# A change to a kernel

A Trainium2 kernel in Tile. Each change is traced through the code before it is run; then its result is given, and at the end why.

## The inputs

From the reference program:

~~~python
D_MODEL = 1024
BATCH = 1
SEQ = 512
DEPTH = 1
GRID_W = 64
WIN_H_MAX = 8
WIN_W = 16
ATTN_HEADS = 8
ATTN_HEAD_DIM = 64
ATTN_WIDTH = ATTN_HEADS * ATTN_HEAD_DIM
DN_HEADS = 4
DN_HEAD_DIM = 128
DN_WIDTH = DN_HEADS * DN_HEAD_DIM
DN_CONV = 5
DN_CHUNK = 64
D_MIX = ATTN_WIDTH + DN_WIDTH
IN_COLS = 3 * ATTN_WIDTH + 4 * DN_WIDTH + 4 * DN_HEADS
N_GROUPS = 8
EXPERTS_PER_GROUP = 8
N_EXPERTS = N_GROUPS * EXPERTS_PER_GROUP
TOP_K_IN_GROUP = 2
D_EXPERT = D_MODEL // 4
MOE_BLOCK = 256
EPS = 1e-6
ML_HEADS = 4
ML_HEAD_DIM = 256
ML_W = ML_HEADS * ML_HEAD_DIM
ML_CHUNK = 64
SC_W = D_MODEL
CONV_K = 3
SB_HEADS = 16
SB_HEAD_DIM = 64
SB_W = SB_HEADS * SB_HEAD_DIM
SB_BLOCK = 128
N_BRANCH = 3
D_FF = 4 * D_MODEL
SPLIT_SIZES = (ML_W, ML_W, ML_W, ML_W, ML_HEADS, ML_HEADS,
               SC_W, SC_W, SC_W,
               SB_W, SB_W, SB_W,
               D_MODEL, D_MODEL, D_MODEL)
N_IN = sum(SPLIT_SIZES)
_drawn_inputs = setup_inputs
def setup_inputs(seed=0):
    out = dict(first_inputs(seed))
    for name, value in second_inputs(seed + 1).items():
        if name != "x":
            out[name + "_2"] = value
    return out
def setup_inputs(seed=0):
    import zlib
    import numpy as np
    out = dict(_drawn_inputs(seed))
    spreads = {}
    factors = {'ln1_g': 2.751,
     'attn_q_norm_g': 3.846,
     'attn_k_norm_g': 4.367,
     'attn_out_norm_g': 11.996,
     'dn_out_norm_g': 5.118,
     'ln2_g': 3.954,
     'router_group_b': 6.877,
     'router_expert_b': 4.398,
     'ml_norm_g_2': 149.328,
     'norm_mlp_g_2': 10.296,
     'norm_final_g_2': 23.435,
     'conv_w_2': 2.881,
     'w_sc_proj_2': 2.892,
     'w_sb_proj_2': 4.328}
    for name, (base, spread) in spreads.items():
        noise = np.random.default_rng([zlib.crc32(name.encode()), seed]).standard_normal(out[name].shape)
        drawn = base * np.exp(spread * noise) if base else spread * noise
        out[name] = __import__('jax').numpy.asarray(drawn.astype(out[name].dtype))
    for name, factor in factors.items():
        out[name] = (out[name] * factor).astype(out[name].dtype)
    return out
~~~

## The kernel

This version passes the check below. Parts that the changes do not touch are left out, as marked.

~~~python
import math
from collections import deque
from contextlib import ExitStack
from itertools import chain
import concourse.bass as bass
import concourse.tile as tile
from concourse import mybir
from concourse._compat import with_exitstack
F32 = mybir.dt.float32
F32R = mybir.dt.float32r
BF16 = mybir.dt.bfloat16
I32 = mybir.dt.int32
U32 = mybir.dt.uint32
AF = mybir.ActivationFunctionType
OP = mybir.AluOpType
AX = mybir.AxisListType
PSUM = bass.MemoryType.PSUM
SEQ = 512
D = 1024
EPS = 1e-6
NEG = -1.0e30
def drain(g):
    for _ in g:
        pass
def together(*gens):
    live = list(gens)
    while live:
        live = [g for g in live if next(g, g) is not g]
def pad(dense, g):
# ... lines 30 to 34 left out
    drain(dense)
def merge(*gens):
    live = [[0.0, i, g, w] for i, (g, w) in enumerate(gens)]
# ... lines 38 to 50 left out
class Parts:
    def __init__(self, hi, lo):
        self.hl = (hi, lo)
    def __getitem__(self, i):
        p, a, k, t = i
        return self.hl[a][p, k, t]
class Kern:
    def __init__(self, ctx, tc, A, out, dbg):
        self.ctx, self.tc, self.nc, self.A, self.out, self.dbg = ctx, tc, tc.nc, A, out, dbg
        nc = tc.nc
        self.TE, self.VE, self.SE, self.GE, self.SY = nc.tensor, nc.vector, nc.scalar, nc.gpsimd, nc.sync
# ... lines 62 to 72 stand in the diff
            self.GE.dma_start(self.dbg[name], ap)
    def copy(self, o, i, eng=None):
        if eng is None:
# ... lines 76 to 79 left out
        elif eng == "g":
            self.GE.tensor_copy(o, i)
        else:
            self.SE.copy(o, i)
    def bcast_rows(self, src, n):
        return bass.AP(tensor=src.tensor, offset=src.offset, ap=[[0, 128], [1, n]])
    def add_load(self, ring, fn, kind="job"):
        self.specs.append((ring, fn, kind))
# ... lines 88 to 99 stand in the diff
            self.prefetch()
        return self.loaded[kind].popleft()
    def release(self, ring):
        self.free[ring] += 1
        self.prefetch()
    def ld_fm(self, src, c0, w=256):
# ... lines 106 to 108 left out
        self.add_load("A", f)
# ... lines 110 to 114 left out
    def add_job(self, view, kind, mm, last, parts=None):
# ... lines 116 to 122 left out
    def presplit(self, upto):
        while self.jsplit < min(upto, self.jlimit):
            j = self.jobs[self.jsplit]
            if j[3] != "second":
                self.cur_raw = self.get()
            ring, raw = self.cur_raw
            src = j[0](raw)
            if j[1] == "fm":
                hl = self.hlp.tile([128, 2, 8, 128], F32R, name="hl_fm", tag="hl")
            elif j[1] == "whole":
                hi, lo = hl = j[5]()
            elif j[1] == "tm":
                hl = self.hlp.tile([128, 2, 2, 512], F32R, name="hl_tm", tag="hl")
            else:
                hl = self.hlp.tile([128, 2, 8, 128], F32R, name="hl_nr", tag="hl")
            if j[1] == "nr":
                self.VE.tensor_copy(hl, self.zeros[:, None, None, :].to_broadcast([128, 2, 8, 128]))
                for (o, s) in src:
                    n = s.shape[2]
                    self.VE.tensor_copy(hl[:, 0, :, o:o + n], s)
                    self.VE.tensor_sub(hl[:, 1, :, o:o + n], s, hl[:, 0, :, o:o + n].bitcast(F32))
            else:
                if j[1] != "whole":
                    hi, lo = hl[:, 0], hl[:, 1]
                self.split(src, hi, lo)
            j[4] = hl
            if j[3] != "first":
                self.release(ring)
            self.jsplit += 1
    def run_jobs(self, n, look=2):
        for _ in range(n):
            self.presplit(self.jptr + 1 + look)
            j = self.jobs[self.jptr]
            self.jptr += 1
            yield from j[2](j[4])
            j[4] = None
# ... lines 159 to 162 left out
        ps = [pool.tile([128, 512], F32, name="acc", tag=tag) for _ in range(n)]
# ... lines 164 to 179 left out
    def tail(self):
        for look in (3, 5, 5, 5, 5, 2):
            yield from self.run_jobs(1, look)
# ... lines 183 to 192 left out
    def catch_up(self, all=True):
# ... lines 194 to 197 left out
        ps = self.pacc.tile([128, 512], F32, name="acc", tag=self.atag)
# ... lines 199 to 223 left out
    def tm(self, src, c0, evac, hsrc, rows=1024, r0=0, k0=0, close=True):
        st = {}
        nu = rows // 512
        for u in range(nu):
            self.ld_tm(src, r0 + u * 512, c0)
            for m in range(2):
                def view(raw, m=m):
                    return raw.rearrange("p (k c) -> p k c", k=4)[:, 2 * m:2 * m + 2, :]
                def mm(hl, u=u, m=m):
                    h = hsrc()
                    first, last = (u == 0 and m == 0), (u == nu - 1 and m == 1)
                    if first:
                        st["ps"] = [self.pacc.tile([128, 512], F32, name="acc", tag=self.atag)
                                    for _ in range(4)]
# ... lines 238 to 282 left out
        nc, A = self.nc, self.A
        cp = self.cp
        jp = tp.tile([128, 128], F32, name="jp")
        self.GE.iota(jp, pattern=[[1, 128]], base=0, channel_multiplier=-1,
                     allow_small_or_imprecise_dtypes=True)
        jq = tp.tile([128, 128], F32, name="jq")
        self.GE.iota(jq, pattern=[[1, 128]], base=-127, channel_multiplier=1,
                     allow_small_or_imprecise_dtypes=True)
# ... lines 291 to 329 left out
        ps = self.psm.tile([128, 128], F32, name="pvr", tag="ps")
# ... lines 331 to 336 left out
    def gain(self, pool, name, src):
        t = pool.tile([128, 1024], F32, name=name)
        self.SY.dma_start(t, self.bcast_rows(src, 1024))
        return t
    def rstd(self, pool, ss, n, scale, tag, bufs=1):
        t = pool.tile([128, n], F32, name="rs_" + tag, tag="rs_" + tag, bufs=bufs)
        self.VE.tensor_scalar(t, ss, scale, EPS, op0=OP.mult, op1=OP.add)
        self.GE.tensor_tensor(t, t, self.mhalf[:, :n], op=OP.pow)
        return t
    def norm_T(self, xsrc, gain, hl, pool, c0=0, c1=4, bufs=2):
        for c in range(c0, c1):
            drain(self.norm_block(xsrc(c), c, gain, hl, pool, bufs))
    def norm_block(self, x, c, gain, hl, pool, bufs=2):
# ... lines 350 to 352 left out
        rs = self.rstd(pool, ss, 1, 1.0 / D, "n", 4)
# ... lines 354 to 368 left out
    def front(self):
        tc, A = self.tc, self.A
# ... lines 371 to 377 left out
        dram = self.ctx.enter_context(tc.tile_pool(name="dram", bufs=1, space=bass.MemoryType.DRAM))
        self.yd = dram.tile([1024, 1024], F32, name="yd")
        self.hd = dram.tile([512, 1024], F32, name="hd")
# ... lines 381 to 401 left out
        self.tm(A["w_out"], 0, lambda c, ps: self.ev_out(c, 0, ps), lambda: self.yT)
        self.tm_whole(A["w_out"], 512, lambda c, ps: self.ev_out(c, 1, ps), lambda: self.yT,
                      lambda: Parts(fr.tile([128, 8, 512], F32R, name="whole0", tag="u1"),
# ... lines 405 to 414 stand in the diff
            self.SY.dma_start(row, A["ln1_g"].rearrange("(a b) -> a b", a=1))
            xs = []
            for c in range(4):
                xt = s0.tile([128, 1024], F32, name="x_in%d" % c)
                src = bass.AP(tensor=x.tensor, offset=x.offset + c * 16 * D, ap=[[64 * D, 8], [D, 16], [1, D]])
                (self.SE if c % 2 else self.SY).dma_start(xt, src)
                xs.append(xt)
            self.prefetch()
            self.consts(s0)
            g1 = [self.pacc.tile([128, 512], F32, name="g1", tag=self.atag) for _ in range(2)]
# ... lines 425 to 433 left out
        with tc.tile_pool(name="s1", bufs=1, reuse_waits="tile") as self.s1:
            drain(self.run_jobs(7))
# ... lines 436 to 440 left out
            drain(self.run_jobs(15))
            drain(prep)
            drain(self.run_jobs(4))
# ... lines 444 to 469 left out
        self.dump("yd", self.yTd.bitcast(F32).rearrange("p a k t -> p (a k t)"))
# ... lines 471 to 474 left out
        self.x1 = self.X1.__enter__().tile([128, 4, 1024], F32, name="x1")
        for c in range(4):
# ... lines 477 to 482 stand in the diff
        self.ring_pool["C"] = self.RC.__enter__()
        self.ring_pool["O"] = self.kp
        self.free["C"], self.free["O"] = 4, 1
        self.prefetch()
# ... lines 487 to 499 stand in the diff
        s = slice(nh * 512, nh * 512 + 512)
        self.VE.tensor_add(self.x1[:, c, s], ps, self.x1[:, c, s])
# ... lines 502 to 507 left out
    def ev_conv(self, j, ps):
        VE, SE = self.VE, self.SE
        raw = self.t2("cv_raw")
        VE.memset(raw[:, 0:2], 0.0)
        VE.memset(raw[:, 514:516], 0.0)
        SE.copy(self.perm(raw[:, 2:514]), ps.rearrange("p (b r i) -> p b r i", b=4, r=8))
# ... lines 514 to 523 left out
        self.SE.activation(th, ps, AF.Tanh, scale=0.5)
        self.VE.scalar_tensor_tensor(th, th, 1.0, ps, op0=OP.add, op1=OP.mult)
# ... lines 526 to 538 left out
    def na_bias(self):
        VE = self.VE
        with self.tc.tile_pool(name="nb", bufs=1, reuse_waits="tile") as nb:
# ... lines 542 to 569 left out
    def headnorm(self, ps, dst):
        s1, VE, SE = self.s1, self.VE, self.SE
# ... lines 572 to 576 left out
        VE.tensor_reduce(ss, v(sq), axis=AX.X, op=OP.add)
        rs = self.rstd(s1, ss, 8, 1.0 / 64, "hn", 2)
# ... lines 579 to 617 left out
        TE, VE, SE, na = self.TE, self.VE, self.SE, self.na
# ... lines 619 to 662 left out
    def na_out(self, cb, po, sm):
        TE, VE, SE, na = self.TE, self.VE, self.SE, self.na
        rc = na.tile([128, 8], F32, name="na_rc", tag="na_rc", bufs=2)
        VE.reciprocal(rc, sm)
        at = na.tile([128, 512], F32, name="na_at", tag="na_at", bufs=1)
# ... lines 668 to 671 left out
        SE.activation(sq, at, AF.Square, accum_out=ss)
        rs = self.rstd(na, ss, 1, 1.0 / 512, "na")
        VE.tensor_scalar(at, at, rs, None, op0=OP.mult)
        py = self.psm.tile([128, 4, 128], F32, name="na_py", tag="ps")
# ... lines 676 to 680 left out
    def dn_prep(self):
        TE, VE, SE, GE, dt, cs_, A = self.TE, self.VE, self.SE, self.GE, self.s1, self.cs, self.A
        tab = self.dtab
        names = ("g", "lbeta", "gc", "gtot", "rowA", "rowQ", "colB", "beta", "s1", "s2", "ks", "eg")
        T = self.T = {n: tab[:, i, :] for i, n in enumerate(names)}
# ... lines 686 to 698 left out
        VE.scalar_tensor_tensor(xx, xx, 0.0, xa, op0=OP.max, op1=OP.add)
# ... lines 700 to 748 left out
        self.GE.affine_select(dd, dd, pattern=[[0, 4], [sg, 128]], channel_multiplier=-sg, base=0,
                              compare_op=OP.is_gt if strict else OP.is_ge, fill=-1000.0)
        self.SE.activation(dd, dd, AF.Exp)
    def dn_tri(self):
        TE, VE, dt, cs_ = self.TE, self.VE, self.s1, self.cs
# ... lines 754 to 757 left out
        for c in range(4):
# ... lines 759 to 764 left out
            for d in range(2):
# ... lines 766 to 772 left out
                us = slice(u0, u0 + 4)
# ... lines 774 to 786 left out
    def dn_inv(self):
        TE, VE, SE, GE, dt = self.TE, self.VE, self.SE, self.GE, self.cs
        DG = dt.tile([128, 32, 32], F32, name="DG")
        VE.transpose(DG.rearrange("p a b -> p (a b)"), self.DGi.rearrange("p a b -> p (a b)"))
        X = dt.tile([128, 32, 32], F32, name="Xs")
# ... lines 792 to 803 left out
        P = u2[:, 3072:4096].rearrange("p (a b) -> p a b", a=32)
# ... lines 805 to 811 left out
        F, B = slice(0, 16), slice(16, 32)
# ... lines 813 to 825 left out
        def banks(name, n, a):
            t = [self.psm.tile([128, a, 512 // a], F32, name=name, tag="ps") for _ in range(min(n, 3))]
            if n == 4:
                t.append(self.psm.tile([128, a, 512 // a], F32, name=name, tag="nao", bufs=1))
            return t
        for us in (F, B):
# ... lines 832 to 841 left out
        for us in (F, B):
# ... lines 843 to 858 left out
        for half in range(2):
            us = slice(8 * half, 8 * half + 8)
# ... lines 861 to 868 left out
        for half in range(2):
            us = slice(8 * half, 8 * half + 8)
# ... lines 871 to 886 left out
    def dn_scan(self):
        TE, VE, SE, GE, ds, T = self.TE, self.VE, self.SE, self.GE, self.ds, self.T
# ... lines 889 to 896 left out
        us = lambda s, d: d * 16 + chunks[s][d] * 4
# ... lines 898 to 971 left out
    def dn_q(self, s, d, S, oacc, done, us, cols, chunks, bc):
        TE, VE, T = self.TE, self.VE, self.T
# ... lines 974 to 983 left out
    def dn_out(self, c, o):
        TE, VE, SE, ds = self.TE, self.VE, self.SE, self.ds
# ... lines 986 to 988 left out
        VE.tensor_reduce(ss, sq, axis=AX.X, op=OP.add)
        rs = self.rstd(ds, ss, 4, 1.0 / 128, "do")
# ... lines 991 to 1005 left out
                          else src.rearrange("o (p j) c -> p (o j c)", j=2))
    def moe_loads(self):
# ... lines 1008 to 1015 stand in the diff
            if left == 14:
                for c in range(4):
# ... lines 1018 to 1025 stand in the diff
        TE, VE, SE, GE, A, tc = self.TE, self.VE, self.SE, self.GE, self.A, self.tc
        self.rankE = mo.tile([128, 4, 64], F32, name="rankE")
        self.E = mo.tile([128, 2, 4, 64], F32, name="E")
# ... lines 1029 to 1032 left out
        self.more = mo.tile([128, 1], I32, name="more")
        self.slots = mo.tile([128, 2, 32], F32, name="slots")
        self.dest = mo.tile([128, 32], U32, name="dest")
# ... lines 1036 to 1038 left out
        self.G = {1: mo.tile([128, 1024], F32, name="G1")}
        GE.memset(self.G[1], 0.0)
        self.i512 = mo.tile([128, 512], F32, name="i512")
        GE.iota(self.i512, pattern=[[1, 512]], base=0, channel_multiplier=0, allow_small_or_imprecise_dtypes=True)
# ... lines 1043 to 1050 left out
        gtb = rt.tile([128, 128], BF16, name="gtb")
        VE.tensor_copy(gtb, self.ge)
        oneb = rt.tile([128, 1], BF16, name="oneb")
# ... lines 1054 to 1056 left out
        GE.iota(val, pattern=[[512, 2], [128, 4]], base=-1024, channel_multiplier=1, allow_small_or_imprecise_dtypes=True)
        lg = rt.tile([128, 4, 72], F32, name="lg")
        mx = mo.tile([128, 4, 8], F32, name="mx")
        ix = rt.tile([128, 4, 8], U32, name="ix")
        m2 = mo.tile([128, 4, 8], F32, name="m2")
# ... lines 1062 to 1068 stand in the diff
        i8 = rt.tile([128, 8], F32, name="i8")
        GE.iota(i8, pattern=[[8, 8]], base=0, channel_multiplier=0, allow_small_or_imprecise_dtypes=True)
        E = self.E
        pc = self.pacc.tile([128, 5, 64], F32, name="r_cum", tag=self.atag)
        rss = rt.tile([128, 4], F32, name="r_ss")
        rs = rt.tile([128, 4], F32, name="rs_r")
        hT = {}
        def length(c):
            sq = self.kp.tile([128, 1024], BF16, name="r_sq", tag="to", bufs=2)
            SE.activation(sq, self.x1[:, c, :], AF.Square, accum_out=rss[:, c:c + 1])
            VE.tensor_scalar(rs[:, c:c + 1], rss[:, c:c + 1], 1.0 / D, EPS, op0=OP.mult, op1=OP.add)
            GE.tensor_tensor(rs[:, c:c + 1], rs[:, c:c + 1], self.mhalf[:, 0:1], op=OP.pow)
# ... lines 1081 to 1092 left out
        def choose(c, pl):
            VE.scalar_tensor_tensor(lg[:, c, :], pl, rs[:, c:c + 1], rb, op0=OP.mult, op1=OP.add)
            yield
            VE.max(mx[:, c, :], lg[:, c, 0:8])
            yield
            VE.max_index(ix[:, c, :], mx[:, c, :], lg[:, c, 0:8])
            yield
            VE.tensor_scalar(gs[:, c:c + 1], ix[:, c, 0:1], 8.0, None, op0=OP.mult)
# ... lines 1101 to 1110 stand in the diff
            VE.max_index(i2[:, c, :], m2[:, c, :], ing[:, c, :])
            yield
            VE.tensor_scalar(ef[:, c, :], i2[:, c, 0:2], gs[:, c:c + 1], None, op0=OP.add)
# ... lines 1114 to 1117 left out
            VE.tensor_tensor(Eb[:, c], E[:, 0, c], E[:, 1, c], op=OP.add)
            yield
        hh = {}
        def high(c):
            hh[c] = rt.tile([128, 8, 128], F32, name="hh", tag="hh", bufs=2)
            x = self.x1[:, c, :].rearrange("t (p k) -> t k p", k=8)
            SE.activation(hh[c], x, AF.Copy, scale=rs[:, c:c + 1])
            SE.dma_start(self.hd[c * 128:(c + 1) * 128, :], hh[c].rearrange("t k p -> t (k p)"))
        def count(c):
# ... lines 1127 to 1131 left out
                    TE.matmul(pc[:, 4, :], oneb, Eb[:, cc, :], start=(cc == 0), stop=(cc == 3))
            VE.tensor_tensor(self.rankE[:, c], pc[:, c, :], Eb[:, c], op=OP.mult)
            VE.tensor_tensor(oh0[:, c], self.iota1[:, None, :].to_broadcast([128, 2, 64]),
# ... lines 1135 to 1141 stand in the diff
                             self.rk[:, :, c, None].to_broadcast([128, 2, 64]), op=OP.is_equal)
            VE.tensor_tensor(self.Ev[:, :, c, 0], E[:, :, c], val[:, :, c, None].to_broadcast([128, 2, 64]), op=OP.mult)
            if c == 3:
                self.lists(0)
                self.fetch(1)
                VE.tensor_copy(self.cnt, pc[:, 4, :])
                GE.tensor_copy(self.lg8, lg[:, :, 0:8])
        oh0 = mo.tile([128, 4, 2, 64], F32, name="oneh0")
        self.g0 = []
        def first(c):
            if c == 0:
                self.g0 += [self.psm.tile([128, 4, 128], F32, name="g_ps", tag=t, **k)
                            for t, k in (("nao", dict(bufs=1)), ("ps", {}))]
# ... lines 1155 to 1157 left out
        def route(c):
            if c < 3:
                length(c)
                def look():
                    pl = logits(c)
                    drain(choose(c, pl))
# ... lines 1164 to 1176 left out
            drain(choose(3, pl))
# ... lines 1178 to 1182 left out
    def places(self, pool, kp):
        VE, SE = self.VE, self.SE
        st = pool.tile([128, 8], F32, name="st")
        VE.tensor_reduce(st[:, 7:8], self.cnt, axis=AX.X, op=OP.max)
        VE.tensor_scalar(st[:, 0:7], self.iota1[:, 0:7], 64.0, None, op0=OP.mult)
        VE.tensor_tensor(st[:, 0:7], st[:, 0:7], st[:, 7:8].to_broadcast([128, 7]), op=OP.is_lt)
        VE.tensor_reduce(st[:, 7:8], st[:, 0:7], axis=AX.X, op=OP.add)
        VE.tensor_copy(self.more, st[:, 7:8])
        mx, m2 = self.mx, self.m2
        g3 = pool.tile([128, 3, 4], F32, name="g3")
        gp, e1, dn = (g3[:, i, :] for i in range(3))
        ge = self.lg8
        VE.tensor_tensor(ge, ge, mx[:, :, 0:1].to_broadcast([128, 4, 8]), op=OP.subtract)
        SE.activation(ge, ge, AF.Exp)
        VE.tensor_reduce(gp, ge, axis=AX.X, op=OP.add)
        VE.reciprocal(gp, gp)
        VE.tensor_sub(e1, m2[:, :, 1], m2[:, :, 0])
        SE.activation(e1, e1, AF.Exp)
        VE.tensor_scalar(dn, e1, 1.0, None, op0=OP.add)
        VE.reciprocal(dn, dn)
        VE.tensor_mul(self.gates[:, 0, :], gp, dn)
        VE.tensor_mul(self.gates[:, 1, :], self.gates[:, 0, :], e1)
# ... lines 1205 to 1211 stand in the diff
        for n in range(8):
            k, c = divmod(n, 4)
            for o in range(2):
                self.TE.matmul(ps[64 * o:64 * o + 64], self.R[:, k, c, :], self.Ev[:, k, c, i, o::2],
                               start=(n == 0), stop=(n == 7))
        if i:
            VE.tensor_copy(self.slots[:, 1], ps)
            return
        d = self.d32
        VE.tensor_scalar(d, ps, 1024.0, None, op0=OP.add)
        VE.tensor_scalar(self.slots[:, 0], d, 512.0, -512.0, op0=OP.is_ge, op1=OP.mult)
        VE.tensor_add(self.slots[:, 0], self.slots[:, 0], d)
        VE.tensor_copy(self.tok, self.slots[:, 0])
        VE.tensor_copy(self.dest, d)
    def fetch(self, p, ix=None):
        self.GE.indirect_dma_start(
            out=self.G[p % 2][:, :], out_offset=None, in_=self.hd[:, :],
            in_offset=bass.IndirectOffsetOnAxis(ap=self.tok[:, p:p + 1] if ix is None else ix, axis=0),
            bounds_check=511, oob_is_err=False)
    def turned(self, pool, g):
        xt = pool.tile([128, 8, 128], F32, name="XT", tag="XT", bufs=2)
        for b in range(2):
            ps = self.psm.tile([128, 4, 128], F32, name="g_ps", tag="ps")
            for k in range(4):
                self.TE.transpose(ps[:, k, :], g[:, (4 * b + k) * 128:(4 * b + k + 1) * 128], self.ident)
            self.gathered(xt, ps, b)
        return xt
# ... lines 1239 to 1241 left out
    def gate_up(self, pool, xt, w):
        TE, VE, SE = self.TE, self.VE, self.SE
        pg = self.psm.tile([128, 512], F32, name="gu", tag="ps")
        for m, k, e in [(m, k, e) for m in range(2) for k in range(8) for e in range(2)]:
            if m and not k and not e:
                yield
            TE.matmul(pg[64 * e:64 * e + 64, m * 256:(m + 1) * 256], xt[:, k, 64 * e:64 * e + 64],
                      w[2 * m + e][:, k * 256:(k + 1) * 256], start=(m == 0 and k == 0),
                      stop=(m == 1 and k == 7), skip_group_check=True)
        sg = pool.tile([128, 256], F32, name="sg", tag="sg")
        SE.activation(sg, pg[:, 0:256], AF.Silu)
        hd = pool.tile([128, 2, 128], F32, name="hd", tag="hd")
        VE.tensor_tensor(hd, sg.rearrange("s (p j) -> s j p", j=2), pg[:, 256:512].rearrange("s (p j) -> s j p", j=2),
                         op=OP.mult)
        yield hd
    def hid_T(self, pool, hd):
        ps = self.psm.tile([128, 2, 128], F32, name="h_ps", tag="ps")
        for j in range(2):
            self.TE.transpose(ps[:, j, :], hd[:, j, :], self.ident)
        ht = pool.tile([128, 2, 128], F32, name="ht", tag="ht", bufs=2)
        self.VE.tensor_copy(ht, ps)
        return ht
    def down(self, ht, w, sl, to, ob):
        TE, VE, SE = self.TE, self.VE, self.SE
        if to is not None:
            VE.tensor_scalar(to, self.i512, sl[:, 0:1], None, op0=OP.is_equal)
        for nh in range(2):
            s = slice(nh * 512, nh * 512 + 512)
            po = self.pacc.tile([128, 512], F32, name="dn_o", tag=self.atag)
            for j in range(2):
                for e in range(2):
                    TE.matmul(po[64 * e:64 * e + 64, :], ht[:, j, 64 * e:64 * e + 64],
                              w[e].rearrange("p (j c) -> p j c", j=2)[:, j, s], start=(j == 0), stop=(j == 1))
            if to is None:
                SE.activation(ob[:, s], po, AF.Copy, scale=sl[:, 1:2])
                continue
            SE.activation(ob[:, 0, s], po, AF.Copy, scale=sl[:, 1:2])
# ... lines 1279 to 1290 stand in the diff
        tc = self.tc
        kp = self.kp
        W = tc.tile_pool(name="mw", bufs=1, reuse_waits="tile")
        mw = W.__enter__()
        self.G[0] = mw.tile([128, 1024], F32, name="G0")
        self.GE.memset(self.G[0], 0.0)
# ... lines 1297 to 1374 stand in the diff
            ring, t = self.get("sum")
            for k in range(2):
                self.VE.tensor_add(self.x1[:, c, :], self.x1[:, c, :], t[:, k * 1024:(k + 1) * 1024])
            self.release(ring)
    def moe_rest(self, mg):
        nc, tc, VE, A = self.nc, self.tc, self.VE, self.A
        with tc.For_i(0, self.rounds) as _:
            VE.tensor_scalar(self.rk, self.rk, -64.0, None, op0=OP.add)
# ... lines 1383 to 1385 left out
            for i in range(2):
                self.lists(i)
            with tc.For_i(0, 32) as p:
                tk = mg.tile([128, 1], U32, name="tk")
                VE.tensor_copy(tk, self.tok[:, bass.ds(p, 1)])
                sl = mg.tile([128, 2], F32, name="sl")
# ... lines 1392 to 1394 left out
                xt = self.turned(mg, self.G[0])
                w = []
                for n in range(6):
                    t = self.ring_pool["B"].tile([128, 2048], F32, name="rawB", tag="rawB")
                    e = bass.ds(p * 2 + n % 2, 1)
                    if n < 4:
                        self.ld_gu(t, e, ("gate", "up")[n // 2])
                    else:
                        self.ld_down(t, e)
                    w.append(t)
                for hd in self.gate_up(mg, xt, w[:4]):
                    pass
# ... lines 1407 to 1413 stand in the diff
    def b2_loads(self):
        A = self.A
        w2 = A["w_in_2"]
        hs = lambda: self.hT2
# ... lines 1418 to 1444 left out
        def up(q):
            for j in range(4):
                self.fm(A["w_up_2"], 1024 * q + 256 * j,
                        [lambda ps, q=q, j=2 * j + m: self.ev_up(q, j, ps) for m in range(2)], lambda: self.hT4)
        def down(q):
            for nh in range(2):
                if q == 3 and nh == 1:
                    self.tm_whole(A["w_down_2"], 512, lambda c, ps: self.ev_res(c, 1, ps, True), lambda: self.uT[3],
                                  lambda: self.b2.tile([128, 2, 8, 512], F32R, name="whole", tag="hT"), r0=1024 * q)
                else:
                    self.tm(A["w_down_2"], nh * 512, lambda c, ps, nh=nh: self.ev_res(c, nh, ps),
                            lambda q=q: self.uT[q], r0=1024 * q)
# ... lines 1457 to 1464 left out
    def b2_consts(self, p, sb):
        VE = self.VE
        def r(name, fn, dt=BF16, p=p):
# ... lines 1468 to 1479 left out
        for i in range(2):
            self.GE.dma_start(self.bif[:, i:i + 1], self.A["b_if_2"][4 * i:4 * i + 4].rearrange("(a b) -> a b", b=1))
    def norm_results(self, gain, hl, pool):
        tc = self.tc
        E = mybir.EngineType
        self.adds_ps = lambda: self.pat.tile([128, 512], F32, name="cb_l", tag="at")
        nb = [self.norm_block(self.x1[:, c, :], c, gain, hl, pool, 4) for c in range(4)]
        with tc.manual_schedule(engines={E.PE, E.DVE, E.Activation}):
            next(self.adds)
            self.SE.copy(pool.tile([1, 1], F32, name="pin"), self.x1[0:1, 0, 0:1])
            tab = tc.keep_in_program_order(self.SE.preload_act_table_set("natural_log_exp_and_others"))
            self.after_tab = tc.issue_after(tab.ins)
            self.after_tab.__enter__()
# ... lines 1493 to 1499 stand in the diff
        self.second_block()
        self.after_tab.__exit__(None, None, None)
    def second_block(self):
        tc, A = self.tc, self.A
# ... lines 1504 to 1509 left out
        self.pstag = "at"
        with tc.tile_pool(name="b2h", bufs=1, reuse_waits="tile") as bh:
            self.hT2 = b2.tile([128, 2, 8, 512], F32R, name="hT2", tag="hT")
# ... lines 1513 to 1520 stand in the diff
                self.sbt, self.gate_t = {}, {}
                drain(self.first)
                drain(self.run_jobs(1))
                with tc.issue_after(self.normed.ins):
                    self.b2_consts(bh, self.sb)
                drain(self.run_jobs(2))
                with tc.manual_schedule(engines={mybir.EngineType.PE}):
                    for g in range(4):
                        pad(self.run_jobs(6 if g < 3 else 8), self.sb_group(g))
            self.dump("ysb", self.yA.bitcast(F32).rearrange("p a k t -> p (a k t)"))
            drain(self.run_jobs(8))
            with tc.tile_pool(name="ml", bufs=1, reuse_waits="tile") as self.ml:
                self.mlt = {}
                drain(self.run_jobs(9))
                for h in range(4):
                    drain(merge((self.run_jobs(8), 1.0), (self.ml_head(h), 1.0)))
                drain(self.run_jobs(8))
            self.dump("yml", self.yA.bitcast(F32).rearrange("p a k t -> p (a k t)"))
            with tc.tile_pool(name="sc", bufs=1, reuse_waits="tile") as self.sc:
                self.sct = {}
                self.yB = self.sc.tile([128, 2, 8, 512], F32R, name="yB", tag="yB")
                drain(self.run_jobs(24))
                self.dump("ysc", self.yB.bitcast(F32).rearrange("p a k t -> p (a k t)"))
                self.yM = self.yA
                drain(self.run_jobs(16))
# ... lines 1546 to 1552 left out
                with tc.tile_pool(name="mln", bufs=1, reuse_waits="tile") as self.bn:
                    self.gm = self.gain(self.bn, "g_mlp", A["norm_mlp_g_2"])
                    self.hT4 = b2.tile([128, 2, 8, 512], F32R, name="hT4", tag="hT")
                    with tc.manual_schedule(engines={mybir.EngineType.PE}):
                        drain(self.run_jobs(2))
                        drain(self.tail())
# ... lines 1559 to 1563 left out
        with tc.tile_pool(name="mlp", bufs=1, reuse_waits="tile") as mp:
# ... lines 1565 to 1569 left out
            drain(first)
            drain(self.run_jobs(55))
            drain(self.tail())
# ... lines 1573 to 1576 left out
        TE, VE, SE, sb = self.TE, self.VE, self.SE, self.sb
# ... lines 1578 to 1598 left out
        return [self.pat.tile([128, 512], F32, name=name, tag="at") for _ in range(3)]
# ... lines 1600 to 1602 left out
        VE, sb = self.VE, self.sb
# ... lines 1604 to 1615 left out
    def sb_pair(self, hp):
        TE, VE, SE, GE, sb = self.TE, self.VE, self.SE, self.GE, self.sb
# ... lines 1618 to 1637 left out
        sp = []
        for e in range(2):
# ... lines 1640 to 1646 left out
            hl = sb.tile([128, 2, 1280], F32R, name="sb_hl", tag="sb_hl", bufs=2)
# ... lines 1648 to 1658 left out
        for e in range(2):
            t, hl, sm = sp[e]
# ... lines 1661 to 1700 left out
                self.gate_q = self.ml.tile([128, 4, 512], F32, name="gate", tag=nm, bufs=1)
            t = self.gate_q[:, j % 4, :]
        else:
            t = self.sc.tile([128, 512], F32, name="gate", tag="gate", bufs=2)
# ... lines 1705 to 1708 left out
        VE = self.VE
# ... lines 1710 to 1714 left out
        VE.tensor_tensor(t, t, ps, op=OP.mult)
# ... lines 1716 to 1718 left out
    def ev_if(self, ps):
        TE, VE, SE, ml = self.TE, self.VE, self.SE, self.ml
        it = ml.tile([128, 2, 512], F32, name="ml_i", tag="ml_y", bufs=1)[0:4, 0, :]
        VE.tensor_scalar(it, ps[0:4, :], self.bif[:, 0:1], None, op0=OP.add)
        tmp = ml.tile([128, 1280], F32, name="ml_f", tag="ml_P", bufs=1)
# ... lines 1724 to 1730 left out
        VE.scalar_tensor_tensor(t, ft, 0.0, t, op0=OP.min, op1=OP.subtract)
        on = self.ones[0:4, 0:1].to_broadcast([4, 512])
        VE.tensor_tensor_scan(ft, on, t, 0.0, op0=OP.mult, op1=OP.add)
        VE.tensor_sub(it, it, ft)
        VE.tensor_tensor_scan(t, it, it, 0.0, op0=OP.max, op1=OP.max)
# ... lines 1736 to 1751 left out
        TE, VE, SE, ml = self.TE, self.VE, self.SE, self.ml
# ... lines 1753 to 1771 left out
    def ml_head(self, h):
        TE, VE, SE, ml = self.TE, self.VE, self.SE, self.ml
        self.catch_up()
        q, k, v, og = (self.mlt.pop((n, h)) for n in "qkvo")
        sel = self.pick[:, h:h + 1].to_broadcast([36, 128])
# ... lines 1777 to 1783 left out
        P = ml.tile([128, 1280], F32, name="ml_P", tag="ml_P", bufs=1)
# ... lines 1785 to 1799 left out
        TE.matmul(pm, sel, self.GM[1], start=True, stop=True)
# ... lines 1801 to 1818 left out
        VE.tensor_tensor(rd, pd, rd, op=OP.max)
# ... lines 1820 to 1830 left out
        rs = P[:, 0:512]
        SE.activation(rs, pr, AF.Ln, scale=1.0 / 256, bias=self.epsc)
        SE.activation(rs, rs, AF.Exp, scale=-0.5)
# ... lines 1834 to 1839 left out
        VE, SE, sc = self.VE, self.SE, self.sc
# ... lines 1841 to 1857 left out
    def ev_res(self, c, nh, ps, last=False):
# ... lines 1859 to 1869 left out
    def ev_mid(self, c, ps):
# ... lines 1871 to 1874 left out
        self.defer(lambda: drain(g), 4)
# ... lines 1876 to 1884 left out
def kernel_fn(ctx: ExitStack, tc: tile.TileContext, A, out, dbg=None):
    k = Kern(ctx, tc, A, out, dbg)
    k.cp = ctx.enter_context(tc.tile_pool(name="consts", bufs=1))
    k.hlp = ctx.enter_context(tc.tile_pool(name="hlp", bufs=3, side="right"))
    k.ring_pool = {"A": ctx.enter_context(tc.tile_pool(name="ringA", bufs=2)), "H": k.hlp}
    k.free["A"] = 2
    with tc.tile_pool(name="pacc", bufs=4, space=PSUM) as k.pacc, tc.tile_pool(name="psm", bufs=3, space=PSUM) as k.psm:
# ... lines 1892 to 1907 left out
def kernel(**inputs):
# ... lines 1909 to 1912 left out
    arrays, A = {}, {}
    for name, a in layout(inputs).items():
        arrays["in_%s_dram" % name] = a
        A[name] = nc.dram_tensor("in_%s_dram" % name, a.shape, mybir.dt.from_np(a.dtype),
# ... lines 1917 to 1922 left out
~~~

## The check

Each version is built for the chip and then run in the instruction-level simulator with its race detector on. The run must end, and the outputs must be finite and agree with the reference within bounds. A version can fail by a data race, a semaphore race, a deadlock, NaN or inf, wrong values, a read of memory that it has not written, or a refusal by the build. The simulator fills memory that was never written with NaN and refuses most reads of bytes that still belong to an earlier tile. Tile gives a tile its slot at its first write; tiles of one tag take their slots in the order in which the code first writes them, while other ready work may be reordered; a deadlock over slots is found when the kernel is built. The race detector takes semaphore waits and drains, with what follows from them, as order. Queue order serves between TensorE's matmuls and transposes, except in the row-tile case below; on another engine it does not order a compute instruction's write after an earlier compute instruction's read, whatever the distance. It also counts as data races, when nothing orders them, two engines on one PSUM bank and 32-partition quadrant, reads included; two matmuls from different row tiles of one tiling mode into one bank and quadrant; and two Pool instructions in which different Q7 cores both read or both write the same 16 partitions, the cores being counted from each operand's start partition. A wait on an engine's compute instruction covers its earlier compute instructions. Most reads of SBUF or PSUM bytes last written under another tensor's name are refused, padding included.

## Change 1, to the kernel above

~~~diff
--- before.py
+++ after.py
@@ -62,11 +62,11 @@
         self.flip = 0
         self.pstag = "ps"
         self.specs, self.sptr = [], 0
-        self.loaded = {"job": deque(), "moe": deque(), "sum": deque()}
+        self.loaded = {"job": deque(), "moe": deque(), "sum": deque(), "buf": deque()}
         self.free = {}
         self.later = deque()
         self.step = 0
-        self.scattered = self.idle_pool = False
+        self.scattered = self.idle_pool = self.hold = False
         self.jobs, self.jsplit, self.jptr = [], 0, 0
     def dump(self, name, ap):
         if self.dbg and name in self.dbg:
@@ -88,12 +88,16 @@
     def prefetch(self):
         while self.sptr < len(self.specs):
             ring, fn, kind = self.specs[self.sptr]
-            if self.free.get(ring, 0) <= 0 or kind == "sum" and not self.scattered:
+            if self.free.get(ring, 0) <= 0 or kind == "sum" and not self.scattered or kind == "job" and self.hold:
                 return
             self.free[ring] -= 1
             self.sptr += 1
-            t = self.ring_pool[ring].tile([128, 2048], F32, name="raw" + ring, tag=dict(H="hl", O="ob").get(ring, "raw" + ring))
-            fn(t)
+            tag = dict(H="hl", O="ob").get(ring, "raw" + ring)
+            if kind == "buf":
+                t = self.ring_pool[ring].tile([128, 2, 1024], F32R, name="buf", tag=tag)
+            else:
+                t = self.ring_pool[ring].tile([128, 2048], F32, name="raw" + ring, tag=tag)
+                fn(t)
             self.loaded[kind].append((ring, t))
     def get(self, kind="job"):
         if not self.loaded[kind]:
@@ -405,10 +409,7 @@
                                     self.tt.tile([128, 8, 512], F32R, name="whole1", tag="TT")))
         self.jlimit = len(self.jobs)
         self.moe_loads()
-        n = len(self.specs)
         self.b2_loads()
-        sp = self.specs
-        sp[n - 2:n + 2] = sp[n:n + 2] + sp[n - 2:n]
         x = A["x"]
         with tc.tile_pool(name="s0", bufs=1) as s0:
             row = s0.tile([1, 1024], F32, name="g1")
@@ -477,6 +478,7 @@
             self.SY.dma_start(self.x1[:, c, :], x[c * 128:(c + 1) * 128, :])
         self.KP = tc.tile_pool(name="res", bufs=1, side="right", reuse_waits="tile")
         self.kp = self.KP.__enter__()
+        self.g_mix = self.gain(self.kp, "g_mix", A["norm_mix_g_2"])
         self.M = tc.tile_pool(name="mo", bufs=1, side="right", reuse_waits="tile")
         mo = self.M.__enter__()
         self.RC = tc.tile_pool(name="ringC", bufs=4, side="right", reuse_waits="tile")
@@ -487,13 +489,16 @@
         with tc.tile_pool(name="rt", bufs=1, side="right", reuse_waits="tile") as rt:
             self.router(mo, rt)
             drain(self.run_jobs(2))
-            drain(self.tail())
+            for i, look in enumerate((3, 5, 5, 5, 5, 2)):
+                drain(self.run_jobs(1, look))
+                if i == 1:
+                    self.free["H"] = 3
+                    self.prefetch()
         TP.__exit__(None, None, None)
         L.__exit__(None, None, None)
         self.RB = tc.tile_pool(name="ringB", bufs=8, reuse_waits="tile")
         self.ring_pool["B"] = self.RB.__enter__()
         self.free["B"] = 8
-        self.free["H"] = 3
         self.prefetch()
         self.dump("x1", self.x1.rearrange("p c d -> p (c d)"))
     def ev_out(self, c, nh, ps):
@@ -1008,8 +1013,9 @@
         us = []
         gu = lambda p, nm: [lambda t, e=2 * p + e: self.ld_gu(t, e, nm) for e in range(2)]
         dn = lambda p: [lambda t, e=2 * p + e: self.ld_down(t, e) for e in range(2)]
-        for p in range(31):
-            us += gu(p, "gate") + (dn(p - 1) if p else []) + gu(p, "up")
+        us += gu(0, "gate") + gu(0, "up") + dn(0) + gu(1, "gate") + gu(1, "up")
+        for p in range(2, 31):
+            us += gu(p, "gate") + dn(p - 1) + gu(p, "up")
         us += gu(31, "gate") + gu(31, "up") + dn(30) + dn(31)
         for n, f in enumerate(us):
             left = len(us) - n
@@ -1018,8 +1024,10 @@
                     self.add_load("B", lambda t, c=c: self.SY.dma_start(
                         t.rearrange("p (k d) -> p k d", k=2),
                         self.yd[:, :].rearrange("(k c p) d -> c p k d", k=2, c=4)[c]), "sum")
-            ring = "O" if n == 0 else "CCCCAABBHBBHBBHBB"[(n - 1) % 17]
-            if left <= 8 or left <= 32 and ring == "A":
+            if left == 4:
+                self.add_load("B", None, "buf")
+            ring = "O" if n == 0 else "CCCCAAHHHBBBBBBBB"[(n - 1) % 17]
+            if left <= 8 or left <= 20 and ring == "A":
                 ring = "B"
             self.add_load(ring, f, "moe")
     def router(self, mo, rt):
@@ -1062,7 +1070,7 @@
         i2 = rt.tile([128, 4, 8], U32, name="i2")
         gs = rt.tile([128, 4], F32, name="gs")
         oh = rt.tile([128, 4, 8], F32, name="oh")
-        sel = rt.tile([128, 4, 8, 8], F32, name="sel")
+        sel = rt.tile([128, 8, 8], F32, name="sel")
         ing = rt.tile([128, 4, 8], F32, name="ing")
         ef = rt.tile([128, 4, 2], F32, name="ef")
         Eb = rt.tile([128, 4, 64], BF16, name="Eb")
@@ -1101,10 +1109,10 @@
             yield
             VE.tensor_scalar(oh[:, c, :], i8, gs[:, c:c + 1], None, op0=OP.is_equal)
             yield
-            VE.tensor_tensor(sel[:, c], lg[:, c, 8:72].rearrange("p (g j) -> p g j", g=8),
+            VE.tensor_tensor(sel, lg[:, c, 8:72].rearrange("p (g j) -> p g j", g=8),
                              oh[:, c, :, None].to_broadcast([128, 8, 8]), op=OP.mult)
             yield
-            VE.tensor_reduce(ing[:, c], sel[:, c].rearrange("p g j -> p j g"), axis=AX.X, op=OP.add)
+            VE.tensor_reduce(ing[:, c], sel.rearrange("p g j -> p j g"), axis=AX.X, op=OP.add)
             yield
             VE.max(m2[:, c, :], ing[:, c, :])
             yield
@@ -1135,7 +1143,7 @@
                              self.rankE[:, c, 0:2, None].to_broadcast([128, 2, 64]), op=OP.is_equal)
             if c == 3:
                 first(3)
-            tmp = rt.tile([128, 2, 64], F32, name="r_tmp", tag="r_tmp", bufs=2)
+            tmp = rt.tile([128, 2, 64], F32, name="r_tmp", tag="r_tmp", bufs=1)
             VE.tensor_tensor(tmp, E[:, :, c], self.rankE[:, c, None, :].to_broadcast([128, 2, 64]), op=OP.mult)
             VE.tensor_reduce(self.rk[:, :, c], tmp, axis=AX.X, op=OP.add)
             VE.tensor_tensor(self.R[:, :, c], self.iota1[:, None, :].to_broadcast([128, 2, 64]),
@@ -1205,7 +1213,6 @@
         for k in range(2):
             VE.tensor_tensor(self.Ev[:, k, :, 1, :], self.E[:, k], self.gates[:, k, :, None].to_broadcast([128, 4, 64]),
                              op=OP.mult)
-        self.lists(1)
     def lists(self, i):
         VE = self.VE
         ps = self.psm.tile([128, 32], F32, name="r_l", tag="ps")
@@ -1279,12 +1286,14 @@
             VE.scalar_tensor_tensor(ob[:, 1, s], po, sl[:, 1:2], ob[:, 0, s].bitcast(F32), op0=OP.mult, op1=OP.subtract)
     def adds_ps(self):
         return self.pacc.tile([128, 512], F32, name="cb_l", tag=self.atag)
-    def add_results(self, to, ob):
+    def add_results(self, rs):
         for c, nh in [(c, nh) for c in range(4) for nh in range(2)]:
             s = slice(nh * 512, nh * 512 + 512)
             ps = self.adds_ps()
-            for a in range(2):
-                self.TE.matmul(ps, to[:, c * 128:(c + 1) * 128], ob[:, a, s], start=(a == 0), stop=(a == 1))
+            for i, (to, ob) in enumerate(rs):
+                for a in range(2):
+                    self.TE.matmul(ps, to[:, c * 128:(c + 1) * 128], ob[:, a, s], start=(i == 0 and a == 0),
+                                   stop=(i == len(rs) - 1 and a == 1))
             self.VE.tensor_add(self.x1[:, c, s], self.x1[:, c, s], ps)
             yield
     def moe(self):
@@ -1297,78 +1306,83 @@
         xt = mw.tile([128, 8, 128], F32, name="XT", tag="XT", bufs=2)
         for b in range(2):
             self.gathered(xt, self.g0[b], b)
-        obs = None
+        obs = []
+        def gate(p):
+            w = [self.get("moe") for _ in range(2)]
+            wt = [t for _, t in w]
+            gu = self.gate_up(mw, xt, wt)
+            next(gu)
+            for ring, _ in w:
+                self.release(ring)
+            return gu, wt
+        def up(gu, wt):
+            w = [self.get("moe") for _ in range(2)]
+            wt.extend(t for _, t in w)
+            hd = next(gu)
+            for ring, _ in w:
+                self.release(ring)
+            return hd
+        def finish(r, ht):
+            w = [self.get("moe") for _ in range(2)]
+            wt = [t for _, t in w]
+            sl = self.slots[:, :, r]
+            if r < self.FAR:
+                if not obs:
+                    obs.append(kp.tile([128, 2048], F32, name="obs", tag="ob"))
+                ob = obs[0][:, r % 2 * 1024:r % 2 * 1024 + 1024]
+                self.down(ht, wt, sl, None, ob)
+                self.GE.indirect_dma_start(
+                    out=self.yd[:, :], out_offset=bass.IndirectOffsetOnAxis(ap=self.dest[:, r:r + 1], axis=0),
+                    in_=ob, in_offset=None, bounds_check=1023, oob_is_err=False)
+                self.scattered = r == self.FAR - 1
+                res = []
+            else:
+                to = kp.tile([128, 512], F32R, name="to", tag="to", bufs=2)
+                ob = self.get("buf")[1] if r == 30 else kp.tile([128, 2, 1024], F32R, name="ob", tag="ob")
+                self.down(ht, wt, sl, to, ob)
+                res = [(to, ob)]
+            for ring, _ in w:
+                self.release(ring)
+            return res
+        self.hold = True
         with tc.manual_schedule(engines={mybir.EngineType.PE}):
-            ht, adds = None, iter(())
-            for p in range(33):
+            for p in range(32):
                 if p + 2 < 32:
                     self.fetch(p + 2)
-                if p < 32:
-                    w = [self.get("moe") for _ in range(2)]
-                    wt = [t for _, t in w]
-                    gu = self.gate_up(mw, xt, wt)
-                    next(gu)
-                    for ring, _ in w:
-                        self.release(ring)
-                    if not p:
-                        self.places(mw, kp)
-                        self.rounds = tc.nc.values_load(self.more[0:1, 0:1], min_val=0, max_val=7,
-                                                        skip_runtime_bounds_check_because="a count of at most seven comparisons")
+                if not p:
+                    self.places(mw, kp)
+                    self.rounds = tc.nc.values_load(self.more[0:1, 0:1], min_val=0, max_val=7,
+                                                    skip_runtime_bounds_check_because="a count of at most seven comparisons")
+                gu = gate(p)
                 if p == 30:
                     self.take_results(0, 2)
-                def up():
-                    w = [self.get("moe") for _ in range(2)]
-                    wt.extend(t for _, t in w)
-                    hd = next(gu)
-                    for ring, _ in w:
-                        self.release(ring)
-                    return hd
-                if p == 31:
-                    hd2 = up()
-                if 0 < p < 32:
-                    ht = self.hid_T(mw, hd)
-                if p == 31:
-                    hd = hd2
-                elif p == 32:
-                    self.jlimit = len(self.jobs)
-                    self.idle_pool = True
-                    self.presplit(self.jptr + 3)
-                    self.idle_pool = False
-                if p:
-                    wd = [self.get("moe") for _ in range(2)]
-                    wl = [t for _, t in wd]
-                    sl = self.slots[:, :, p - 1]
-                    if p <= self.FAR:
-                        if obs is None:
-                            obs = kp.tile([128, 2048], F32, name="obs", tag="ob")
-                        ob = obs[:, p % 2 * 1024:p % 2 * 1024 + 1024]
-                        self.down(ht, wl, sl, None, ob)
-                        self.GE.indirect_dma_start(
-                            out=self.yd[:, :], out_offset=bass.IndirectOffsetOnAxis(ap=self.dest[:, p - 1:p], axis=0),
-                            in_=ob, in_offset=None, bounds_check=1023, oob_is_err=False)
-                        self.scattered = p == self.FAR
-                    else:
-                        to = kp.tile([128, 512], F32R, name="to", tag="to", bufs=2)
-                        ob = kp.tile([128, 2, 1024], F32R, name="ob", tag="ob")
-                        self.down(ht, wl, sl, to, ob)
-                        adds = self.add_results(to, ob)
-                    for ring, _ in wd:
-                        self.release(ring)
-                if p < 31:
-                    xt = self.turned(mw, self.G[(p + 1) % 2])
-                    hd = up()
+                if p in (0, 31):
+                    last, hd = (hd, up(*gu)) if p else (None, up(*gu))
+                    if not p:
+                        self.lists(1)
+                        finish(0, self.hid_T(mw, hd))
+                        xt = self.turned(mw, self.G[1])
+                        continue
+                    ht = self.hid_T(mw, last), self.hid_T(mw, hd)
+                    adds = finish(30, ht[0])
+                    adds += finish(31, ht[1])
+                    break
+                res = finish(p - 1, self.hid_T(mw, hd)) if p > 1 else []
+                xt = self.turned(mw, self.G[(p + 1) % 2])
+                hd = up(*gu)
                 if p == 30:
                     self.take_results(2, 4)
-                if p == 31:
-                    ht = self.hid_T(mw, hd)
-                if p < 32:
-                    drain(adds)
+                if res:
+                    drain(self.add_results(res))
         self.moe_rest(mw)
+        self.jlimit = len(self.jobs)
+        self.hold = False
+        self.prefetch()
         W.__exit__(None, None, None)
         self.RC.__exit__(None, None, None)
         self.M.__exit__(None, None, None)
         self.RB.__exit__(None, None, None)
-        self.adds = adds
+        self.adds = self.add_results(adds)
     FAR = 26
     def take_results(self, c0, c1):
         for c in range(c0, c1):
@@ -1407,7 +1421,7 @@
                 ob = self.ring_pool["B"].tile([128, 2, 1024], F32R, name="obB", tag="rawB")
                 to = self.ring_pool["B"].tile([128, 2048], F32R, name="toB", tag="rawB")
                 self.down(self.hid_T(mg, hd), w[4:], sl, to[:, 0:512], ob)
-                drain(self.add_results(to[:, 0:512], ob))
+                drain(self.add_results([(to[:, 0:512], ob)]))
     REG = ((0, 0, 512), (1, 0, 384), (2, 0, 256), (1, 384, 128))
     FLAT = (0, 512, 1024, 896)
     BANKS = ((0, 512), (512, 512), (1024, 256))
@@ -1493,7 +1507,12 @@
             next(self.adds)
             ad = self.adds
             first = self.halves(3, self.pat, "at")
-            for g in "aa0aa10aa2101233f2f3f":
+            for g in "aa0aa10aa2s10s1233f2f3f":
+                if g == "s":
+                    self.idle_pool = True
+                    self.presplit(self.jsplit + 1)
+                    self.idle_pool = False
+                    continue
                 next(ad if g == "a" else first if g == "f" else nb[int(g)])
             self.first = first
     def second(self):
@@ -1513,8 +1532,7 @@
             self.merged = bh.tile([128, 8, 512], F32, name="merged")
             self.yA = bh.tile([128, 2, 8, 512], F32R, name="yA")
             with tc.tile_pool(name="b2n", bufs=1, reuse_waits="tile") as bn:
-                g = self.gain(bn, "g_mix", A["norm_mix_g_2"])
-                self.norm_results(g, self.hT2, bn)
+                self.norm_results(self.g_mix, self.hT2, bn)
             self.KP.__exit__(None, None, None)
             self.dump("x2", self.x1.rearrange("p c d -> p (c d)"))
             with tc.tile_pool(name="sb", bufs=1, reuse_waits="tile") as self.sb:
~~~

### Trace

1. Hunks in order.
- `loaded` gains "buf", and `hold` is added.
- `prefetch` holds back "job" specs while `hold` is set. It creates a "buf" tile `[128, 2, 1024]` F32R on the ring's tag without a load.
- `front` drops the swap of two moe and two job specs.
- `g_mix` moves from pool `bn` to `kp` (4096 B per partition).
- `tail` is unrolled, with `free["H"] = 3` set after its second job.
- `moe_loads` has a new order, a "buf" spec on ring B at `left == 4`, and a new ring string.
- `sel` loses its chunk dimension, and `r_tmp` gets bufs=1.
- `lists(1)` leaves `places`.
- `add_results` takes a list of pairs.
- The `moe` loop is rewritten, and `self.adds` is created after the pool exits.
- `moe_rest` passes a one-pair list.
- `norm_results` gains two "s" presplits, and `second_block` uses `self.g_mix`.

2. Does the load order match the gets? `us` holds 4+2+4 = 10, then 29·6 = 174, then 8: 192 in all. Trip p=0 takes gate(0), up(0), dn(0). Trip 1 takes gate(1) and up(1), with `res = []` because `p > 1` is false. Trip 2 takes gate(2), dn(1), up(2). Trip 30 takes gate(30), dn(29), up(30). Trip 31 takes gate, up, dn(30), dn(31). The spec list reads exactly so.

3. Can the rings starve? The sum specs sit at `left == 14`, n=178, just before gate(30). All of n<178 is consumed and released by then. `scattered` became true at r=25 (p=26). Four sums take B. n=178 and 179 have index 7 and 8, ring H. n=180..183 have index 9..12, ring B, which makes eight B slots. `take_results(0, 2)` and `(2, 4)` return four. Then n=184..187, buf, and 188..190 make eight, and 191 follows the first release. `get("buf")` comes after the gets for dn(30), so the deque is not empty. No starvation by count.

4. Do the hl slots in `tail` block? At i=1 the look is 5, so `presplit` reaches past the last of six jobs. The three H loads are therefore traced after every hl split. They wait only for job matmuls already traced, so no cycle.

5. `sel` with one copy: each `tensor_tensor` write waits for the previous chunk's `tensor_reduce`, both on VectorE and tracked as tile accesses. `r_tmp` is alike. Growth on the right side is 4096 − 768 − 512 = 2816 B while `rt` is open; the total cannot be formed from the printed lines.

6. Is slots[:, 1] written before `finish(0)`? `self.lists(1)` stands directly before it, and `places` has written Ev and the gates earlier. The gather buffers: `fetch(2)` at p=0 fills G[0], `turned` reads G[1] at p=0 and G[0] at p=1, and `fetch(3)` comes after the G[1] read. Those are ordered.

7. Trip 31: `hd` has one slot and `up` writes hd(31) before hid_T of hd(30) is traced. The VectorE write waits for the PE transposes. On PE they follow the up matmuls and need nothing of hd(31). The pg bank holds one of three "ps" slots, leaving room for h_ps. No cycle. `ht` has two slots for two tiles, and `to` likewise.

8. Where does the r=30 result live? `ob = self.get("buf")[1] if r == 30` is a tile of `ring_pool["B"]`, tag rawB. The r=31 `ob` is in `kp`. Each is first written by `down`. Every byte is written: `ob[:, 0, s]` and `ob[:, 1, s]` for both nh.

9. In `moe_rest` each inner trip makes eight rawB tiles: six weights, `obB`, `toB`. One slot is still held by buf. Six weights take six of the seven, and `toB` and `obB` take the seventh and a slot freed by `gate_up`. No deadlock from that.

10. When is buf read? Last by `add_results(adds)`. The order printed is `W.__exit__`, `RC.__exit__`, `M.__exit__`, `self.RB.__exit__(None, None, None)`, and then `self.adds = self.add_results(adds)`. It is a generator, so nothing has run. The first `next(self.adds)` is in `norm_results`, after b2h, hT2, merged, yA and bn are opened. The matmul `TE.matmul(ps, to[...], ob[:, a, s], ...)` for i=0 thus reads a tile whose pool is closed. `kp` is closed after `norm_results`, so `to` and the r=31 tile are read before their pool is closed; buf is not.

11. Does anything take the bytes? RB was 8·8192 = 65536 B on the left side. Left-side pools opened afterwards hold hT2 (32768), merged (16384) and yA (32768), 81920 B in all, so an overlap is likely; the b2 opening lines are left out. hT2 is filled by `norm_block`, whose steps "0" and "1" interleave with the adds in "aa0aa10aa2". If the reuse wait covers only readers traced before the exit, hT2 data can land in the buffer while matmuls still need it. If it covers all readers, a write to hT2 ordered ahead of remaining adds on a manually scheduled engine could block instead; a late enough write would be harmless. The body of `norm_block` is left out, so the step that writes hT2 is not known.

12. Remaining places. Two `next(self.adds)` calls and six "a" make eight, equal to 4·2 chunks. Both "s" steps come after the last add, and each splits one job. `halves(3, ...)` may want a third split; its lines are left out. `hold = False` is followed by `prefetch`, so ring A is filled before those splits. `g_mix` is loaded in full by `gain` and read before `KP.__exit__`. The matmul group flags start at i=0, a=0 and stop at the last pair, one bank per chunk.

13. Weighing: ordering, counts and flags close. The open fault is buf in ring B, read after `self.RB.__exit__`, where later tiles may own its bytes. The likeliest forecast is a refused read of bytes outside their tile's life. A build deadlock or refusal is next. A pass remains possible if reuse waits follow the late readers and buf's slot lies under merged or yA.

Verdict before the run: it reads memory that it has not written, or goes out of bounds (chance of passing: 36 in 100).

### Result

The version deadlocked.

~~~text
DeadlockException: Deadlock detected!
Tile rawB_6975 (needed by I-6888, BassTileLoopBlock from kernel.py::1395) is waiting for a slot of tag 'rawB' (without tag= or offset=, a tile's tag is its name) of pool 'ringB' (bufs=8); only 1 of that tag's slots is held (by buf_6762), but this control-flow block can't start until as many are free as its body uses.
Tile rawA_7201 (needed by I-7202, InstDMACopy from kernel.py::112) is waiting for a slot of tag 'rawA' (without tag= or offset=, a tile's tag is its name) of pool 'ringA' (bufs=2); all of that tag's slots are held by rawA_7078, rawA_7080.
If the tiles on a line above must be live at the same time, raise bufs= for their tag or give some of them another tag.
  line 1937, in kernel: with tile.TileContext(nc) as tc:
~~~

## Trying a fix

The message's first line says that the loop block at line 1395 cannot start: its body uses eight `rawB` slots of `ringB` (six weights, `obB`, `toB`), and `buf_6762` holds one of the eight. Step 9 let `toB` and `obB` reuse slots inside the trip, but the block needs all eight free at entry. `buf` is last read by `self.adds`, stepped in `norm_results` after `moe_rest`; these adds update `x1`, as the loop does, so `buf` cannot be freed first. `self.add_load("B", None, "buf")` set this off. The `rawA_7201` line is likely a consequence: splits behind the loop have not freed `rawA_7078` and `rawA_7080`. The repair needs 8192 B outside the loop's tags and alive past `self.RB.__exit__`. Ring H offers that without draining the adds early, and also removes the late read of a closed pool.

~~~diff
--- before.py
+++ after.py
@@ -1026,5 +1026,5 @@
                         self.yd[:, :].rearrange("(k c p) d -> c p k d", k=2, c=4)[c]), "sum")
             if left == 4:
-                self.add_load("B", None, "buf")
+                self.add_load("H", None, "buf")
             ring = "O" if n == 0 else "CCCCAAHHHBBBBBBBB"[(n - 1) % 17]
             if left <= 8 or left <= 20 and ring == "A":
~~~

The loop then finds eight free `rawB` slots. At `left == 4` no load still uses H (`gate(30)` has released n=178 and 179 by then), so `buf` has a free slot, of equal size. The loop uses no `hl` tile. Both "s" splits follow the last add; even a third split waits only for adds already traced. Space does not grow. The remaining risk lies in what the deadlock hid: left-out lines of `halves`, `split` and `norm_block`, and races around the moved splits. Chance of passing: 77 in 100.

The patched version passed the check.

The pass confirms that `buf` on ring H lets the loop block start; the version was not run on a chip. The patch cures the fault for the check and keeps both last results' adds in `norm_results`. It gives up one `hl` slot until the reads of `buf` end. "Step 9 let `toB` and `obB` reuse slots" overstates: step 9 gave one of them the free seventh slot, and only the other a reused one. "The repair needs 8192 B outside the loop's tags" is too strict: the message itself names raising `bufs=`, and a ninth `rawB` slot would leave eight for the loop. That was not tried; it would take 8192 B more and leave the read of `buf` after `self.RB.__exit__`.

## Why change 1 failed

A control-flow block starts only when, of each tag from which its body itself makes all the tiles that it uses, as many slots are free as the body uses (at most `bufs`); slots that come free inside the body do not lower that number. For tag `rawB` the first half is in the deadlock message. The second shows in this loop: four weights are last read in `gate_up`, before `obB` and `toB` are written, and seven free slots were still too few. Slots are still reused inside the body: in the patched version, which passed, one inner trip makes two `dn_o` and eight `cb_l` tiles on one tag of `pacc`, which has four slots. Before the change the result that outlived the loop lay in `kp` under tag "ob", and every ring B load had been released, so the loop found the whole ring free.

On a chip. The build stops while the instructions are being ordered, so no program exists and nothing reaches a chip.

The trace in hindsight. Step 9 went wrong. It visited the right place and counted rightly: "each inner trip makes eight rawB tiles", with one slot "still held by buf". It then let one of `toB` and `obB` take a slot freed by `gate_up`, and ended "No deadlock from that". It assumed without checking that a slot reused inside the body lowers what the block needs before it starts. Step 13's statement that the counts close rests on the same error.

Step 10 found the other half, that `buf` is last read after the pool exits, and so after the loop, but never joined it to step 9. It went on to ask who owns the bytes after `self.RB.__exit__`, and step 13 ranked a refused read first. The build stopped with a deadlock, so whether that read would be refused was never run. The patched version has no such late read of a ringB tile.

Step 3's load and release count is right for the straight-line part, but it ended before the loop.

To carry over. When a change keeps a tile live across a Tile loop or another control-flow block, find where the tile is last read, and compare the slots of its tag that are left free with the slots that the body uses. If the body makes no more tiles of the tag than `bufs`, one slot for each of them is the safe count, even where some are dead before others are written. If it makes more, they share the slots, and the block can need no more than all of them.
